# A change to a kernel

A Trainium2 kernel in Tile. Each change is traced through the code before it is run; then its result is given, and at the end why.

## The inputs

From the reference program:

~~~python
D_MODEL = 1024
BATCH = 1
SEQ = 1024
DEPTH = 1
GRID_W = 64
N_HEADS_A = 8
HEAD_DIM = 64
W_ATTN = N_HEADS_A * HEAD_DIM
WIN_H = 8
WIN_W = 16
N_BLOCKS_B = 8
BLOCK_W = 64
W_LRU = N_BLOCKS_B * BLOCK_W
CONV_W = 4
C_LRU = 8.0
SPLITS = (W_ATTN, W_ATTN, W_ATTN, W_ATTN, W_LRU, W_LRU, D_MODEL, D_MODEL)
D_IN = sum(SPLITS)
ALPHA = (2 * DEPTH) ** 0.25
BETA = (8 * DEPTH) ** -0.25
LN_EPS = 1e-5
kernel_name = "hybrid_natten_rglru_deepnorm_encoder"
_drawn_inputs = setup_inputs
def setup_inputs(seed: int = 0) -> dict:
    key = jax.random.key(seed)
    ks = jax.random.split(key, 16)
    f32 = jnp.float32
    D = D_MODEL
    x = jax.random.normal(ks[0], (BATCH, SEQ, D), f32)
    emb_ln_g = 1.0 + 0.01 * jax.random.normal(ks[1], (D,), f32)
    emb_ln_b = 0.01 * jax.random.normal(ks[2], (D,), f32)
    w_in = jax.random.normal(ks[3], (DEPTH, D, D_IN), f32) * D ** -0.5
    rpb = 0.1 * jax.random.normal(ks[4], (DEPTH, N_HEADS_A, 2 * WIN_H - 1, 2 * WIN_W - 1), f32)
    conv_w = jax.random.normal(ks[5], (DEPTH, CONV_W, W_LRU), f32) * CONV_W ** -0.5
    conv_b = 0.01 * jax.random.normal(ks[6], (DEPTH, W_LRU), f32)
    lru_gate_w = jax.random.normal(ks[7], (DEPTH, 2, 2, N_BLOCKS_B, BLOCK_W, BLOCK_W), f32) * BLOCK_W ** -0.5
    lru_gate_b = 0.01 * jax.random.normal(ks[8], (DEPTH, 2, 2, N_BLOCKS_B, BLOCK_W), f32)
    a_c = jax.random.uniform(ks[9], (DEPTH, 2, W_LRU), f32, 0.9, 0.999)
    a_base = a_c ** (1.0 / C_LRU)
    lru_lambda = jnp.log(a_base) - jnp.log1p(-a_base)
    w_branch_attn = jax.random.normal(ks[10], (DEPTH, W_ATTN, D), f32) * (W_ATTN ** -0.5) * BETA
    w_branch_lru = jax.random.normal(ks[11], (DEPTH, W_LRU, D), f32) * (W_LRU ** -0.5) * BETA
    b_merge = 0.01 * jax.random.normal(ks[12], (DEPTH, 2, D), f32)
    w_out = jax.random.normal(ks[13], (DEPTH, D, D), f32) * (D ** -0.5) * BETA
    ln_g = 1.0 + 0.01 * jax.random.normal(ks[14], (DEPTH, D), f32)
    ln_b = 0.01 * jax.random.normal(ks[15], (DEPTH, D), f32)
    return {"x": x, "emb_ln_g": emb_ln_g, "emb_ln_b": emb_ln_b, "w_in": w_in, "rpb": rpb,
            "conv_w": conv_w, "conv_b": conv_b, "lru_gate_w": lru_gate_w, "lru_gate_b": lru_gate_b,
            "lru_lambda": lru_lambda, "w_branch_attn": w_branch_attn, "w_branch_lru": w_branch_lru,
            "b_merge": b_merge, "w_out": w_out, "ln_g": ln_g, "ln_b": ln_b}
def setup_inputs(seed=0):
    import zlib
    import numpy as np
    out = dict(_drawn_inputs(seed))
    spreads = {}
    factors = {'emb_ln_g': 5.257,
     'emb_ln_b': 4.091,
     'rpb': 8.0,
     'conv_b': 5.943,
     'lru_gate_b': 64.0,
     'w_branch_attn': 3.997,
     'b_merge': 35.963,
     'ln_g': 33.115,
     'ln_b': 32.956}
    for name, (base, spread) in spreads.items():
        noise = np.random.default_rng([zlib.crc32(name.encode()), seed]).standard_normal(out[name].shape)
        drawn = base * np.exp(spread * noise) if base else spread * noise
        out[name] = __import__('jax').numpy.asarray(drawn.astype(out[name].dtype))
    for name, factor in factors.items():
        out[name] = (out[name] * factor).astype(out[name].dtype)
    return out
~~~

## The kernel

This version passes the check below. Parts that the changes do not touch are left out, as marked.

~~~python
import itertools
import math
from contextlib import ExitStack
import concourse.bass as bass
import concourse.tile as tile
from concourse import mybir
from concourse._compat import with_exitstack
from concourse.masks import make_identity
F32 = mybir.dt.float32
F32R = mybir.dt.float32r
AF = mybir.ActivationFunctionType
ALU = mybir.AluOpType
P = 128
S = 1024
D = 1024
NK = D // P
H = 8
DH = 64
GR, GC = 16, 64
NT = S // P
HALF = 512
ALPHA = 2.0 ** 0.25
EPS = 1e-5
TWICE = 4.0
C_LRU = 8.0
N_PAIR = 17
WARM = 18, 4, 6
CONV_AT = (14, 31, 52, 73)
GATE_AT = (21, 31, 42, 52, 63, 73, 84, 94)
LATE_AT = (109, 109, 110, 111, 112)
HEAD_AT = 116
LO_POOL = ("a11", "a22")
HI_POOL = ("a12", "s2", "s1", "s3", "s4")
U_PAIRS = (1, 6)
BLOCKS = (1, 0, 6, 2, 3, 4, 5, 7)
SCORES = (0, 1, 2, 5, 6, 7, 3, 4)
PV_LAG = 3
FILL = (16, 20, 20, 20, 20, 20, 20, 20, 12)
BIAS_W = 7 * P
SM_CW, SM_CB, SM_GB, SM_LAM, SM_BM, SM_N = 0, 16, 20, 36, 44, 60
HALVES = ((slice(0, 64), slice(64, P)), (slice(64, P), slice(0, 64)))
TILES = [(slice(0, GR), slice(8 * i, 8 * i + 8)) for i in range(NT)]
def near(t):
    return range(max(t - 1, 0), min(t + 2, NT))
def tiled(ap, n):
    return ap[:, n * HALF:(n + 1) * HALF].rearrange("p (j r c) -> p j r c", r=GR, c=8)
def gridded(ap, n):
    return ap.rearrange("p (r j c) -> p j r c", r=GR, c=8)[:, 4 * n:4 * n + 4]
@with_exitstack
def encoder_kernel(ctx, tc, x, gb1, gb, w_qk, w_v, w_s, w_ba, w_bb, w_gate, smalls, bias, w_out, out):
    nc = tc.nc
    V, A, G, PE, SP = nc.vector, nc.scalar, nc.gpsimd, nc.tensor, nc.sync
    def pool(name, side="left", **kw):
        return tc.alloc_tile_pool(name=name, bufs=1, side=side, reuse_waits="tile", **kw)
    ps0 = tc.alloc_tile_pool(name="ps0", bufs=4, space=bass.MemoryType.PSUM, reuse_waits="tile")
    psg = tc.alloc_tile_pool(name="psg", bufs=1, space=bass.MemoryType.PSUM, reuse_waits="tile")
    banks = [ps0]
    dram = tc.alloc_tile_pool(name="dram", bufs=1, space=bass.MemoryType.DRAM)
# ... lines 59 to 65 left out
    def bank(name):
        if turns:
            return banks[0].tile([P, HALF], F32, tag=next(turns[0]), bufs=2, name=name)
        if banks[0] is ps0:
            return ps0.tile([P, HALF], F32, tag=f"b{next(places)}", bufs=1, name=name)
        return banks[0].tile([P, HALF], F32, tag="bank", name=name)
    h_d = dram.tile([NT, P, D], F32, name="h_d")
    v_d = dram.tile([4, P, NT, 4 * DH], F32, name="v_d")
    q_d = dram.tile([H // 2, P, 2, S], F32, name="q_d")
    k_d = dram.tile([H // 2, P, 2, S], F32, name="k_d")
    rs_d = dram.tile([H, NT, P], F32, name="rs_d")
    za_d = dram.tile([4, P, S], F32, name="za_d")
    zb_d = dram.tile([4, P, S], F32, name="zb_d")
    yb_d = dram.tile([4, P, S], F32, name="yb_d")
    ga_d = dram.tile([NK, P, S], F32, name="ga_d")
    gb_d = dram.tile([NK, P, S], F32, name="gb_d")
    ident = cst.tile([P, P], F32, name="ident")
    make_identity(nc, ident[:])
    eps_t = cst.tile([P, 1], F32, name="eps_t")
    V.memset(eps_t[:], EPS)
    eps_z = cst.tile([P, 1], F32, name="eps_z")
    V.memset(eps_z[:], EPS * TWICE * TWICE)
    smh = cst.tile([P, SM_N], F32, name="smh")
    warm = cst.tile([P, 1], F32, name="warm")
    A.activation(warm[:], eps_t[:], AF.Sqrt)
    sm = cst.tile([P, SM_N], F32, name="sm")
    def pair(pl, shape, name, **kw):
        return [pl.tile(shape, F32R, name=f"{name}_{c}", **({**kw, "tag": kw["tag"] + c} if "tag" in kw else kw))
                for c in "hl"]
    B11 = pair(hb, [P, 4, HALF], "b11")
    B21 = pair(hb, [P, 4, HALF], "b21")
    B22 = pair(hb, [P, 4, HALF], "b22")
    B12 = pair(hb12, [P, 4, HALF], "b12")
    blocks = [[B11, B12], [B21, B22]]
    def lo_of(eng, lo, full, hi):
        eng.tensor_tensor(lo, full, hi.bitcast(F32), ALU.subtract)
    def mm3(o, ops, quantum=None, first=True, last=True):
        prods = [p for (lh, ll), (rh, rl) in ops for p in ((lh, rh), (ll, rh), (lh, rl))]
        for i, (a, b) in enumerate(prods):
            PE.matmul(o, a, b, start=first and i == 0, stop=last and i == len(prods) - 1,
                      skip_group_check=not (first and last))
            if quantum and i % quantum == quantum - 1:
                yield
    def run(gen):
        for _ in gen:
            pass
    OPS = ("a11", "a12", "s2", "s1", "s3", "s4", "a22")
    INTO = dict(s2="a11", s3="a11", a22="a11", s4="s1")
# ... lines 114 to 118 left out
    wv = [[wsp.tile([P, HALF], F32R, tag=t, bufs=2 if t == "a22" else 1, name=f"wv{c}{k}")
           for k, t in enumerate(v_tags[8 * c:8 * c + 8])] for c in range(2)]
    gb_t = [[wsp.tile([P, HALF], F32, tag=f"s{2 * z + c + 1}", name=f"gb{z}{c}") for c in range(2)] for z in range(2)]
    wvs = [hts[0].tile([P, 4, HALF], F32, tag="ht4" + c, name=f"wvs{c}") for c in "hl"]
    gb_row = hts[2].tile([16, P], F32, tag="ht1h", name="gb_row")
    gb_col = hts[2].tile([P, 16], F32, tag="ht1l", name="gb_col")
    zero = wsp.tile([P, P], mybir.dt.bfloat16, tag="a21", name="zero")
# ... lines 126 to 128 left out
    def qk_load(m):
        qk_s[m] = wpl.tile([P, NK, P], F32, tag="ws", bufs=1, name=f"wqk{m}_s")
        SP.dma_start(qk_s[m][:], w_qk[m])
    def qk_hi(m):
        qk_w[m] = pair(wpl, [P, NK, P], f"wqk{m}", tag="w", bufs=2)
        A.copy(qk_w[m][0][:], qk_s[m][:])
    def qk_lo(m):
        hi, lo = qk_w[m]
        lo_of(G, lo[:], qk_s.pop(m)[:], hi[:])
    def qk_prep(m):
        qk_hi(m)
        qk_lo(m)
    xs, sts = {}, {}
    def load_x(i):
        xs[i] = ln.tile([P, D], F32, tag="x", bufs=5, name=f"x{i}")
        if i < 2:
            for sl in halves:
                SP.dma_start(xs[i][:, sl], x[i][:, sl])
        else:
            SP.dma_start(xs[i][:], x[i])
    def load_wv(c):
        for part in ((0,), (1,)) if c == 0 else ((0, 1),):
            k = 2 * (c % 2) + part[0]
            SP.dma_start(wvs[c // 2][:, k:k + len(part), :], w_v[c][:, part[0]:part[-1] + 1])
    def wv_hi(k):
        A.copy(wv[0][k][:], wvs[k // 4][:, k % 4, :])
    def wv_lo(k):
        lo_of(G, wv[1][k][:], wvs[k // 4][:, k % 4, :], wv[0][k][:])
    def warm_up(n):
        for _ in range(n):
            PE.matmul(clock[:, :P], zero[:], zero[:], start=True, stop=True)
    gps = [[psg.tile([P, HALF], F32, name=f"gps{z}{c}") for c in range(2)] for z in range(2)]
    halves = [slice(c * HALF, (c + 1) * HALF) for c in range(2)]
    def gb_spread(z, c):
        for k in range(4):
            r = 8 * z + 4 * c + k
            PE.transpose(gps[z][c][:, k * P:(k + 1) * P], gb_col[:, r:r + 1].to_broadcast([P, P]), ident[:])
    def gb_copy(z, c):
        A.copy(gb_t[z][c][:], gps[z][c][:])
    def ln_stats(i):
        st, mv, e = (ln.tile([P, n], F32, tag=f"ln{n}{c}", bufs=2, name=f"ln{i}{c}")
                     for n, c in ((12, "t"), (2, "m"), (4, "e")))
        sts[i] = st, mv, e[:, 3:4], e[:, 0:3]
        sd, ve = sts[i][2:]
        for c in range(2):
            V.bn_stats(st[:, 6 * c:6 * c + 6], xs[i][:, halves[c]])
        V.bn_aggr(mv[:], st[:].rearrange("p (c s) -> p c s", c=2))
        V.tensor_scalar(ve[:, 0:1], mv[:, 1:2], EPS, -0.5, ALU.add, ALU.mult)
    def ln_root(i):
        st, mv, sd, ve = sts[i]
        A.activation(sd, mv[:, 1:2], AF.Sqrt, bias=eps_t[:])
    def ln_sums(i):
        ln_stats(i)
        ln_root(i)
    def ln_rstd(i):
        st, mv, sd, ve = sts[i]
        V.reciprocal(sd, sd)
        V.tensor_scalar(ve[:, 1:2], sd, sd, ve[:, 0:1], ALU.mult, ALU.mult)
        V.tensor_scalar(sd, ve[:, 1:2], 1.5, sd, ALU.add, ALU.mult)
    def ln_v(i, c):
        z, (st, mv, sd, ve), sl = xs[i], sts[i], halves[c]
        V.scalar_tensor_tensor(z[:, sl], z[:, sl], mv[:, 0:1], gps[0][c][:], ALU.subtract, ALU.mult)
        if c == 0:
            ln_rstd(i)
        V.scalar_tensor_tensor(z[:, sl], z[:, sl], sd, gps[1][c][:], ALU.mult, ALU.add)
    def ln_scale(i):
        z, (st, mv, sd, ve) = xs[i], sts[i]
        ln_rstd(i)
        V.tensor_scalar(ve[:, 2:3], mv[:, 0:1], -1.0, sd, ALU.mult, ALU.mult)
        A.activation(z[:], z[:], AF.Identity, bias=ve[:, 2:3], scale=sd)
    def ln_g(i):
        z = xs[i]
        for c in range(2):
            for w, op in enumerate((ALU.mult, ALU.add)):
                G.tensor_tensor(z[:, halves[c]], z[:, halves[c]], gb_t[w][c][:], op)
    def keep(i):
        SP.dma_start(h_d[i], xs[i][:])
    tps = {}
    def turn(i, kk):
        tp = tps[i, kk] = bank(f"tp{i}_{kk}")
        for k4 in range(4):
            k = 4 * kk + k4
            PE.transpose(tp[:, k4 * P:(k4 + 1) * P], xs[i][:, k * P:(k + 1) * P], ident[:])
    def ti(i):
        return slice((i % 4) * P, (i % 4 + 1) * P)
    def tp4(i, kk):
        return tps[i, kk][:].rearrange("p (k t) -> p k t", k=4)
    def turn_hi(i, kk):
        A.copy(blocks[kk][i // 4][0][:, :, ti(i)], tp4(i, kk))
    def turn_lo(i, kk):
        hi, lo = blocks[kk][i // 4]
        lo_of(V, lo[:, :, ti(i)], tp4(i, kk), hi[:, :, ti(i)])
    Ts = {}
    tt = {}
    def f(t, i):
        return t[:, :, ti(i)].bitcast(F32)
    def t_full(i):
        tag = ("a22", "a21", "a12", "a22")[i - 4]
        tt[i, 3] = wsp.tile([P, 4, P], F32, tag=tag, bufs=2 if tag == "a22" else 1, name=f"t3_{i}")[:]
        t12 = ln.tile([P, 2, 4, P], F32, tag="x", bufs=5, name=f"t12_{i}")
        tt[i, 1], tt[i, 2] = t12[:, 0], t12[:, 1]
        t1, t2, t3 = (tt[i, c] for c in (1, 2, 3))
        A.copy(t3, tp4(i, 0))
        V.tensor_tensor(t1, tp4(i, 0), f(B11[0], i), ALU.subtract)
        V.tensor_tensor(t1, t1, f(B11[1], i), ALU.subtract)
        V.tensor_tensor(t2, tp4(i, 1), t1, ALU.subtract)
        V.tensor_tensor(t3, tp4(i, 1), t3, ALU.subtract)
    def t_last(i):
        t4 = tt[i, 4] = tt[i, 2]
        V.tensor_tensor(t4, f(B21[0], i), t4, ALU.subtract)
        V.tensor_tensor(t4, t4, f(B21[1], i), ALU.add)
    def t_hi(i, *cs):
        for c in cs:
            A.copy(Ts[c][0][:, :, ti(i)], tt[i, c])
    def t_lo(i, *cs):
        for c in cs:
            lo_of(G, Ts[c][1][:, :, ti(i)], tt[i, c], Ts[c][0][:, :, ti(i)])
    vos, vn = {}, {}
    def v_part(i, kind, ks):
        if i not in vos:
            vos[i], vn[i] = bank(f"v{i}"), 0
        for k in ks:
            a = blocks[k // 4][i // 4][kind == "a"][:, k % 4, ti(i)]
            PE.matmul(vos[i][:], a, wv[kind == "w"][k][:], start=vn[i] == 0, stop=vn[i] == 23)
            vn[i] += 1
    outs = {}
    def v_hi(i):
        vs = outs["v", i] = ln.tile([P, H, 2, DH], F32R, tag="vs", bufs=2, name=f"vs{i}")
        A.copy(vs[:, :, 0, :], vos[i][:].rearrange("p (h d) -> p h d", d=DH))
    def v_lo(i):
        vs = outs["v", i]
        lo_of(V, vs[:, :, 1, :], vos.pop(i)[:].rearrange("p (h d) -> p h d", d=DH), vs[:, :, 0, :])
    def v_store(i):
        SP.dma_start(v_d[:, :, i, :].rearrange("h p c -> p h c"),
                     outs.pop(("v", i))[:].rearrange("p (h e) z d -> p h (e z d)", e=2).bitcast(F32))
    qos = {}
    def q_part(m, n, cols=slice(0, HALF)):
        if (m, n) not in qos:
            qos[m, n] = bank(f"q{m}_{n}")
        run(mm3(qos[m, n][:, cols], [([t[:, 4 * kk + k, :] for t in qk_w[m]], [t[:, k, cols] for t in blocks[kk][n]])
                                     for kk in range(2) for k in range(4)]))
    def q_hi(m, n):
        qs = outs["q", m, n] = ln.tile([P, 2, HALF], F32R, tag="vs", bufs=2, name=f"q{m}{n}")
        A.activation(qs[:, 0, :], qos[m, n][:], AF.Copy, scale=0.125)
    def q_lo(m, n):
        qs = outs["q", m, n]
        V.scalar_tensor_tensor(qs[:, 1, :], qos.pop((m, n))[:], 0.125, qs[:, 0, :].bitcast(F32), ALU.mult, ALU.subtract)
    def q_store(m, n):
        qs = outs.pop(("q", m, n))
        SP.dma_start(q_d[m][:, :, halves[n]], qs[:].bitcast(F32))
    s_a, s_w = {}, {}
    def s_load(p, *names):
        for z, o in enumerate(names if p < N_PAIR else ()):
            if p:
                t = wsp.tile([P, 4, P], F32, tag=o, bufs=2 if o == "a22" else 1, name=f"{o}_{p}f")[:]
            else:
                if z == 0:
                    place = dict(pool=ln, tag="x", bufs=5) if o == "a21" else dict(pool=wpl, tag="ws", bufs=1)
                    both = place.pop("pool").tile([P, 2, 4, P], F32, name=f"{o}_{p}f", **place)
                t = both[:, z]
            SP.dma_start(t, w_s[p, ("a11", "a21", "a12", "a22").index(o)])
            s_a[p, o] = t
    def s_sum(p, *names):
        for o in names if p < N_PAIR else ():
            a, b, op = dict(s1=("a21", "a22", ALU.add), s2=("s1", "a11", ALU.subtract),
                            s3=("a11", "a21", ALU.subtract), s4=("a12", "s2", ALU.subtract))[o]
            t = s_a[p, o] = wsp.tile([P, 4, P], F32, tag=o, name=f"{o}_{p}f")[:]
            V.tensor_tensor(t, s_a[p, a], s_a[p, b], op)
    def s_hi(p, o):
        if p < N_PAIR:
            s_w[p, o] = pair(wsp, [P, 4, P], f"w{o}_{p}", tag="w" + o)
            (G.tensor_copy if p and o in HI_POOL else A.copy)(s_w[p, o][0][:], s_a[p, o])
    def s_lo(p, o):
        if p < N_PAIR:
            hi, lo = s_w[p, o]
            lo_of(G if p and o in LO_POOL else V, lo[:], s_a[p, o], hi[:])
    K0, K1, KS, BOTH = range(4), range(4, 8), range(8), range(2)
    A.dma_start(gb_row[:], gb1.rearrange("o z (r f) -> (o z r) f", f=P))
    load_x(0)
    load_wv(0)
    load_wv(1)
    load_x(1)
    load_wv(2)
    load_wv(3)
    load_x(2)
    qk_load(0)
    load_x(3)
    load_x(4)
    SP.dma_start(sm[:], smalls)
    warm_up(WARM[0])
    PE.transpose(clock[:, 256:272], gb_row[:], ident[:16, :16])
    A.copy(gb_col[:], clock[:, 256:272])
    warm_up(WARM[1])
    for z, c in ((0, 0), (1, 0), (0, 1), (1, 1)):
        gb_spread(z, c)
    warm_up(WARM[2])
    ln_sums(0)
    wv_hi(0)
    wv_hi(1)
    ln_v(0, 0)
    turn(0, 0)
    turn_hi(0, 0)
    warm_up(WARM[2])
    v_part(0, "h", (0,))
    ln_v(0, 1)
    keep(0)
    load_x(5)
    turn(0, 1)
    wv_hi(2)
    wv_hi(3)
    turn_hi(0, 1)
    turn_lo(0, 0)
    wv_hi(4)
    wv_hi(5)
    ln_sums(1)
    turn_lo(0, 1)
    wv_hi(6)
    wv_hi(7)
    for k in KS:
        wv_lo(k)
    v_part(0, "h", (1,))
    v_part(0, "a", (0, 1))
    v_part(0, "h", (2,))
    v_part(0, "a", (2,))
    v_part(0, "w", (0,))
    v_part(0, "h", (3,))
    v_part(0, "a", (3,))
    v_part(0, "w", (1,))
    v_part(0, "h", (4, 5))
    v_part(0, "w", (2,))
    v_part(0, "a", (4, 5))
    for k in (6, 7):
        v_part(0, "h", (k,))
        v_part(0, "a", (k,))
    v_part(0, "w", (3, 4))
    ln_v(1, 0)
    ln_v(1, 1)
    keep(1)
    qk_load(1)
    load_x(6)
    turn(1, 0)
    turn_hi(1, 0)
    qk_prep(0)
    v_part(0, "w", (5,))
    v_part(1, "h", K0)
    turn(1, 1)
    turn_hi(1, 1)
    v_part(0, "w", (6,))
    ln_stats(2)
    turn_lo(1, 0)
    ln_root(2)
    for z in BOTH:
        gb_copy(z, 0)
    v_part(1, "w", K0)
    v_part(0, "w", (7,))
    v_hi(0)
    ln_scale(2)
    for z in BOTH:
        gb_copy(z, 1)
    turn_lo(1, 1)
    ln_g(2)
    v_part(1, "h", K1)
    v_part(1, "a", KS)
    v_part(1, "w", K1)
    ln_sums(3)
    q_part(0, 0, slice(0, 256))
    ln_v(3, 0)
    ln_v(3, 1)
    v_hi(1)
    qk_prep(1)
    psg.release()
    pst = tc.alloc_tile_pool(name="pst0", bufs=4, space=bass.MemoryType.PSUM, reuse_waits="tile")
    for c, pl in zip((4, 3, 1, 2), hts):
        Ts[c] = pair(pl, [P, 4, HALF], f"ht{c}", tag=f"ht{c}")
    T1, T2, T3, T4 = (Ts[c] for c in (1, 2, 3, 4))
    def turned_in(i, kk):
        banks[0] = pst
        turn(i, kk)
        turn_hi(i, kk)
        banks[0] = ps0
    def tile_in(i):
        for kk in BOTH:
            turned_in(i, kk)
    def tile_lo(i):
        for kk in BOTH:
            turn_lo(i, kk)
    def ln_next(i):
        ln_sums(i)
        ln_scale(i)
        ln_g(i)
    keep(2)
    keep(3)
    turned_in(2, 0)
    turned_in(3, 0)
    ln_sums(4)
    v_lo(0)
    v_store(0)
    turned_in(2, 1)
    turned_in(3, 1)
    ln_scale(4)
    ln_g(4)
    tile_lo(2)
    tile_lo(3)
    v_lo(1)
    v_store(1)
    load_x(7)
    ln_next(5)
    for kind in "hwa":
        v_part(2, kind, KS)
    keep(4)
    ln_next(6)
    v_hi(2)
    for kind in "hw":
        v_part(3, kind, KS)
    v_lo(2)
    v_store(2)
    keep(5)
    tile_in(4)
    tile_lo(4)
    ln_next(7)
    v_part(3, "a", KS)
    t_full(4)
    v_hi(3)
    v_lo(3)
    v_store(3)
    keep(6)
    q_part(0, 0, slice(256, HALF))
    tile_in(5)
    q_hi(0, 0)
    t_hi(4, 2, 1, 3)
    t_lo(4, 2, 1, 3)
    tile_lo(5)
    q_lo(0, 0)
    q_store(0, 0)
    keep(7)
    t_full(5)
    q_part(1, 0)
    q_hi(1, 0)
    q_lo(1, 0)
    q_store(1, 0)
    t_hi(5, 2, 1, 3)
    t_lo(5, 2, 1, 3)
    for kind in "hwa":
        v_part(4, kind, KS)
    tile_in(6)
    v_hi(4)
    tile_lo(6)
    v_lo(4)
    v_store(4)
    t_full(6)
    t_hi(6, 2, 1, 3)
    t_lo(6, 2, 1, 3)
    for kind in "hwa":
        v_part(5, kind, KS)
    s_load(0, "a11", "a12")
    tile_in(7)
    v_hi(5)
    tile_lo(7)
    v_lo(5)
    v_store(5)
    t_full(7)
    t_hi(7, 2, 1, 3)
    t_lo(7, 2, 1, 3)
    s_load(0, "a21", "a22")
    s_load(1, "a21")
    for kind in "hwa":
        v_part(6, kind, KS)
    v_hi(6)
    v_lo(6)
    v_store(6)
    s_load(1, "a12")
    s_sum(0, "s1", "s2", "s3", "s4")
    for kind in "hwa":
        v_part(7, kind, KS)
    v_hi(7)
    v_lo(7)
    v_store(7)
    s_load(1, "a11")
    for o in OPS[:3]:
        s_hi(0, o)
        s_lo(0, o)
    q_part(0, 1)
    for o in OPS[3:5]:
        s_hi(0, o)
        s_lo(0, o)
    q_hi(0, 1)
    q_lo(0, 1)
    q_store(0, 1)
    s_load(1, "a22")
    q_part(1, 1)
    for o in OPS[5:]:
        s_hi(0, o)
        s_lo(0, o)
    t_last(4)
    q_hi(1, 1)
    t_hi(4, 4)
    t_last(5)
    q_lo(1, 1)
    q_store(1, 1)
    for i in (5, 6, 7):
        if i > 5:
            t_last(i)
        t_hi(i, 4)
    for i in (7, 4, 5, 6):
        t_lo(i, 4)
    for pl in (ln, wpl, hb12, pst, ps0):
        pl.release()
    psd = tc.alloc_tile_pool(name="psd", bufs=1, space=bass.MemoryType.PSUM, reuse_waits="tile")
    banks[0] = tc.alloc_tile_pool(name="ps6", bufs=6, space=bass.MemoryType.PSUM, reuse_waits="tile")
    ev = pool("ev", "right")
    lru = pool("lru", "right")
    sp = lru.tile([P, 8], F32, name="sp")
    nsp = lru.tile([P, 8], F32, name="nsp")
    t0, t1, t2 = (lru.tile([P, 8], F32, name=f"sp{c}") for c in range(3))
    lam = sm[:, SM_LAM:SM_LAM + 8]
    def decay_rates():
        V.tensor_scalar(smh[:], sm[:], 0.5, None, ALU.mult)
        V.tensor_scalar(t0[:], lam, -1.0, None, ALU.mult)
        V.tensor_tensor(t0[:], lam, t0[:], ALU.min)
        A.activation(t0[:], t0[:], AF.Exp)
        yield
        V.tensor_scalar(t1[:], t0[:], 2.0, None, ALU.add)
        V.reciprocal(t1[:], t1[:])
        V.tensor_tensor(t0[:], t0[:], t1[:], ALU.mult)
        V.tensor_tensor(t1[:], t0[:], t0[:], ALU.mult)
        V.tensor_scalar(t2[:], t1[:], 1.0 / 21.0, 1.0 / 19.0, ALU.mult, ALU.add)
        yield
        for n in (17, 15, 13, 11, 9, 7, 5, 3, 1):
            V.tensor_tensor(t2[:], t2[:], t1[:], ALU.mult)
            V.tensor_scalar(t2[:], t2[:], 1.0 / n, None, ALU.add)
            if n in (13, 7, 1):
                yield
        V.tensor_tensor(t2[:], t2[:], t0[:], ALU.mult)
        V.tensor_scalar(t0[:], lam, -1.0, 0.0, ALU.mult, ALU.max)
        V.scalar_tensor_tensor(t0[:], t2[:], 2.0, t0[:], ALU.mult, ALU.add)
        V.tensor_scalar(sp[:], t0[:], C_LRU, None, ALU.mult)
        V.tensor_scalar(nsp[:], t0[:], -C_LRU, None, ALU.mult)
        yield
    ups, ucs, hsum = {}, {}, {}
    def take_u(m0):
        for m in (m0, m0 + 1):
            up = lru.tile([P, S + 3], F32, tag="up", bufs=2, name=f"up{m}")
            V.memset(up[:, 0:2], 0.0)
            V.memset(up[:, S + 2:S + 3], 0.0)
            ups[m] = up
        def consume(mi, n, add, o):
            dst = gridded(ups[m0 + mi][:, 2:2 + S], n)
            if add is None:
                A.copy(dst, tiled(o[:], 0))
            else:
                V.tensor_tensor(dst, tiled(add[:], 0), tiled(o[:], 0), ALU.add)
            return []
        return consume
    def take_zg(dst, m0, name, col=None):
        def consume(mi, n, add, o, c=None):
            c = o if c is None else c
            if add is not None:
                V.tensor_tensor(c[:], add[:], o[:], ALU.add)
            z = ev.tile([P, HALF], F32, tag="z", bufs=5, name=f"{name}{m0}{mi}{n}")
            def squash():
                bias = {} if col is None else dict(bias=smh[:, col + m0 + mi:col + m0 + mi + 1])
                A.activation(z[:], c[:], AF.Tanh, scale=0.5, **bias)
            def store():
                if col is None:
                    V.scalar_tensor_tensor(z[:], z[:], 1.0, c[:], ALU.add, ALU.mult)
                SP.dma_start(dst[m0 + mi][:, n * HALF:(n + 1) * HALF], z[:])
            return [squash, store]
        return consume
    def take_q():
        def consume(mi, n, add, o, c=None):
            c = o if c is None else c
            if add is not None:
                V.tensor_tensor(c[:], add[:], o[:], ALU.add)
            t = lru.tile([P, 2, HALF], F32R, tag=("us0", "r", "i", "us1")[2 * mi + n], name=f"q2{mi}{n}")
            def high():
                A.activation(t[:, 0, :], c[:], AF.Copy, scale=0.125)
            def store():
                V.scalar_tensor_tensor(t[:, 1, :], c[:], 0.125, t[:, 0, :].bitcast(F32), ALU.mult, ALU.subtract)
                SP.dma_start(q_d[2 + mi][:, :, halves[n]], t[:].bitcast(F32))
            return [high, store]
        return consume
    def take_k(m0):
        def consume(mi, n, add, o, c=None):
# ... lines 612 to 615 left out
            t = lru.tile([P, w], F32R, tag=tag, bufs=2, name=f"k{m0}{mi}{n}")
            hi, lo = t[:, :HALF], t[:, HALF:S]
            def high():
                A.copy(hi, c[:])
            def store():
                lo_of(V, lo, c[:], hi)
                SP.dma_start(k_d[m0 + mi][:, :, halves[n]], t[:, :S].rearrange("p (z f) -> p z f", z=2).bitcast(F32))
# ... lines 623 to 625 left out
    def at(slot, pos, f):
        todo.setdefault((slot, pos), []).append(f)
    def conv_stage(t, slot):
        cw = SM_CW + 4 * t
        def begin():
            uc = lru.tile([P, S], F32, tag="uc", bufs=2, name=f"uc{t}")
            gs = ev.tile([P, 4, P], F32, tag="z", bufs=5, name=f"gw{t}")
            SP.dma_start(gs[:], w_gate[t])
            ucs[t] = [uc, [None, None], None, gs]
            A.activation(uc[:], ups[t][:, 0:S], AF.Identity, bias=sm[:, SM_CB + t:SM_CB + t + 1], scale=sm[:, cw:cw + 1])
        def tap(j):
            uc = ucs[t][0]
            V.scalar_tensor_tensor(uc[:], ups[t][:, j:j + S], sm[:, cw + j:cw + j + 1], uc[:], ALU.mult, ALU.add)
        def split(b):
            uc, us = ucs[t][:2]
            own, other = HALVES[b]
            us[b] = lru.tile([P, S], F32R, tag=f"us{b}", name=f"us{t}_{b}")
            A.copy(us[b][own], uc[own])
        def split_lo(b):
            uc, us = ucs[t][:2]
            own, other = HALVES[b]
            lo_of(V, us[b][other], uc[own], us[b][own])
        def weights():
            gw = ucs[t][2] = pair(lru, [P, 4, P], f"gw{t}", tag="gw")
            A.copy(gw[0][:], ucs[t][3][:])
        def weights_lo():
            hi, lo = ucs[t][2]
            lo_of(G, lo[:], ucs[t][3][:], hi[:])
# ... lines 654 to 662 left out
    def gate_stage(t, d, slot):
        g = {}
        def gates(b):
            uc, us, gw, _ = ucs[t]
            if b == 0:
                for c in "ria":
                    g[c] = lru.tile([P, S], F32, tag=c, name=f"{c}{t}_{d}")
            o = psd.tile([P, 2, HALF], F32, tag="gates", name=f"g{t}{d}{b}")
            for n in range(2):
                for z, w in enumerate(gw):
                    PE.matmul(o[:, n, :], w[:, 2 * d + b, :], us[b][:, n * HALF:(n + 1) * HALF], start=z == 0, stop=z == 1)
            g["o"] = o[:].rearrange("p n f -> p (n f)")
        def sigmoid(b, c):
            own, other = HALVES[b]
            src = own if c == "r" else other
            col = SM_GB + (d * 2 + b) * 4 + t
            A.activation(g[c][own], g["o"][src], AF.Sigmoid, bias=sm[src, col:col + 1])
        def gated_input():
            G.tensor_tensor(g["i"][:], g["i"][:], ucs[t][0][:], ALU.mult)
        def decay():
            A.activation(g["a"][:], g["r"][:], AF.Exp, scale=nsp[:, d * 4 + t:d * 4 + t + 1])
        def growth():
            w = g["w"] = lru.tile([P, S], F32, tag="wh", bufs=2, name=f"w{t}_{d}")
            A.activation(w[:], g["r"][:], AF.Tanh, scale=sp[:, d * 4 + t:d * 4 + t + 1])
        def square():
            A.activation(g["r"][:], g["a"][:], AF.Square)
        def left():
            V.scalar_tensor_tensor(g["w"][:], g["r"][:], 1.0, g["w"][:], ALU.add, ALU.mult)
        def root():
            A.activation(g["w"][:], g["w"][:], AF.Sqrt)
        def tables():
            A.activation(warm[:], eps_t[:], AF.Sigmoid)
        def inputs():
            first = S - 1 if d else 0
            V.memset(g["w"][:, first:first + 1], 1.0)
            G.tensor_tensor(g["w"][:], g["i"][:], g["w"][:], ALU.mult)
        def scan():
            st = -1 if d else 1
            w = g["w"]
            V.tensor_tensor_scan(w[:, ::st], g["a"][:, ::st], w[:, ::st], 0.0, ALU.mult, ALU.add)
            if d == 0:
                hsum[t] = w
        def fetch():
            for n in range(2):
                zs = g["out", n] = ev.tile([P, HALF], F32, tag="z", bufs=5, name=f"zs{t}_{n}")
                SP.dma_start(zs[:], zb_d[t][:, n * HALF:(n + 1) * HALF])
        def total():
            V.tensor_tensor(hsum[t][:], g["w"][:], hsum[t][:], ALU.add)
        def gated(n):
            zs = g["out", n]
            V.tensor_tensor(tiled(zs[:], 0), gridded(hsum[t][:], n), tiled(zs[:], 0), ALU.mult)
            SP.dma_start(yb_d[t][:, n * HALF:(n + 1) * HALF], zs[:])
# ... lines 715 to 733 left out
    def late_pools():
        lru.release()
        late["wb"] = pool("wb", "right")
        late["ybp"] = pool("ybp", "right")
        late["yb"] = pair(late["ybp"], [P, 4, S], "yb")
        b_load(1, 0)
    def yb_load(t):
        SP.dma_start(late["yb"][1][:, t, :].bitcast(F32), yb_d[t])
    def yb_hi(t):
        hi, lo = late["yb"]
        A.copy(hi[:, t, :], lo[:, t, :].bitcast(F32))
    def yb_lo(t):
        hi, lo = late["yb"]
        lo_of(V, lo[:, t, :], lo[:, t, :].bitcast(F32), hi[:, t, :])
    def b_load(which, j):
        if j < NK:
            st = b_w[which, j] = ev.tile([P, 4, P], F32, tag="z", bufs=5, name=f"wb{which}{j}")
            SP.dma_start(st[:], (w_ba, w_bb)[which][j])
    def b_split(which, j, eng=None):
        if j < NK:
            st = b_w[which, j]
            hi, lo = b_w[which, j] = pair(late["wb"], [P, 4, P], f"wb{which}{j}", tag="wb", bufs=2)
            if eng is A:
                A.copy(hi[:], st[:])
            else:
                G.tensor_copy(hi[:], st[:])
            lo_of(G, lo[:], st[:], hi[:])
    def head_pool():
        for _ in range(2):
            hts.pop().release()
        late["hd"] = pool("hd", "right")
    def head_start():
        late["hd0"] = pool("hd0", "right")
        load_q(0)
    def load_q(h):
        hd = late["hd" if h % 2 else "hd0"]
        q = hd.tile([P, S], F32R, tag="qs", name=f"qs{h}")
        bt = hd.tile([P, BIAS_W], F32, tag="bias", name=f"bias{h}")
        SP.dma_start(q[:].bitcast(F32), q_d[h // 2][HALVES[h % 2][0]].rearrange("p z s -> (p z) s"))
        SP.dma_start(bt[:], bias[h])
        heads[h] = q, bt
    def load_k(h):
        k = late["hd"].tile([P, 2, S], F32R, tag="ks", bufs=2, name=f"ks{h}")
        SP.dma_start(k[:].rearrange("p z s -> p (z s)").bitcast(F32),
                     k_d[h // 2][HALVES[h % 2][0]].rearrange("p z s -> p (z s)").unsqueeze(1).to_broadcast([DH, 2, 2 * S]))
        heads[h] = heads[h][0], k, heads[h][1]
    def load_head(h):
        if h < H:
            load_q(h)
            load_k(h)
    def gates_a(j):
        return lambda: take_zg(ga_d, 2 * j, "ga", SM_BM)
    def gates_b(j):
        return lambda: take_zg(gb_d, 2 * j, "gb", SM_BM + 8)
# ... lines 788 to 809 left out
    RHS = dict(a11=B11, s2=T2, s3=T3, s1=T1, a12=B21, a22=T4, s4=B22)
    ue, ub, takers = {}, {}, {}
    def evacuate(p, k):
# ... lines 813 to 815 left out
        def u(c):
            ue[c] = ev.tile([P, HALF], F32, tag=f"u{c}", name=f"u{c}_{p}")
            return ue[c][:]
        x = bk["a11"]
        if k == 0:
            A.copy(u(1), x[:])
        elif k == 1:
            return take(0, 0, ue[1], bk["a12"])
        elif k == 2:
            A.copy(u(2), x[:])
        elif k == 3:
            A.copy(u(3), bk["s1"][:])
        elif k == 4:
            return take(1, 1, ue[3], x, **({} if p in U_PAIRS else dict(c=bank(f"c22_{p}"))))
# ... lines 830 to 834 left out
    def product(p, k):
        o = OPS[k]
        into = INTO.get(o, o)
        if into == o:
            ub[p][o] = bank(f"{o}_{p}")
        run(mm3(ub[p][into][:], [([t[:, c, :] for t in s_w[p, o]], [t[:, c, :] for t in RHS[o]]) for c in range(4)],
                first=into == o, last=o in ("a12", "s4", "a22")))
    mt = {}
    def g_load(which, j, n, **kw):
        if j < NK:
            g = mt[which, j, n] = ev.tile([P, HALF], F32, name=f"g{which}{j}{n}", **(kw or dict(tag="z", bufs=5)))
            SP.dma_start(g[:], (ga_d, gb_d)[which][j][:, n * HALF:(n + 1) * HALF])
    def b_group(which, j, n, y, o, ks=range(4)):
        yield from mm3(o[:], [([t[:, k, :] for t in b_w[which, j]], [t[k, n][:] if which == 0 else t[:, k, halves[n]] for t in y])
                              for k in ks],
                       quantum=1, first=ks[0] == 0, last=ks[-1] == 3)
    def b_gate(which, j, n, o):
        sl = slice(n * HALF, (n + 1) * HALF)
        g = mt.pop((which, j, n))
        if which == 1:
            m1 = late["m", j, n] = late["mp"].tile([P, HALF], F32, tag=f"m{j}{n}", name=f"m1{j}{n}")
            V.scalar_tensor_tensor(m1[:], g[:], 1.0, o[:], ALU.add, ALU.mult)
        else:
            V.scalar_tensor_tensor(o[:], g[:], 1.0, o[:], ALU.add, ALU.mult)
# ... lines 859 to 906 left out
    pst = tc.alloc_tile_pool(name="pst", bufs=1, space=bass.MemoryType.PSUM, reuse_waits="tile")
    yb = late["yb"]
    yap = pool("yap")
    ya = [{(k, n): yap.tile([P, HALF], F32R, tag=f"y{z}{k}{n}", name=f"ya{z}{k}{n}") for k in range(4) for n in BOTH}
          for z in BOTH]
    at0 = pool("at0")
    acc = [pst.tile([P, HALF], F32, tag=f"acc{g}", name=f"acc{g}") for g in range(2)]
    probs = [[at0.tile([P, P * len(near(t))], F32, name=f"p{z}_{t}") for t in range(NT)] for z in range(2)]
# ... lines 915 to 920 left out
    def load_v(hp):
        if hp < 4:
            vvs[hp] = at0.tile([P, NT, 2, 2 * DH], F32R, tag="vv", bufs=2, name=f"vv{hp}")
            SP.dma_start(vvs[hp][:].rearrange("p b e c -> p b (e c)").bitcast(F32), v_d[hp])
    def score(h, t):
        q, k, _ = heads[h]
        keys = slice(near(t).start * P, near(t).stop * P)
        o = scs[h, t] = pst.tile([P, HALF], F32, tag="s", bufs=2, name=f"s{h}_{t}")
        for z in range(2):
            PE.matmul(o[:, :P * len(near(t))], q[:, t * P:(t + 1) * P], k[:, z, keys], start=z == 0, stop=z == 1)
    def biased(h, t):
        w = P * len(near(t))
        b0 = 0 if t == 0 else 5 * P if t == NT - 1 else 2 * P
        if h not in sums:
            sums[h] = [at0.tile([P, NT], F32, tag=f"sum{c}", bufs=2, name=f"sum{c}{h}") for c in "ms"]
        o = scs.pop((h, t))
        s = scs[h, t] = at0.tile([P, 3 * P], F32, tag="sc", bufs=2, name=f"sc{h}_{t}")
        V.tensor_tensor_reduce(s[:, :w], o[:, :w], heads[h][2][:, b0:b0 + w], -1.0, 3.0e38, ALU.add, ALU.min,
                               accum_out=sums[h][0][:, t:t + 1])
    def exped(h, t):
        w = P * len(near(t))
        A.activation(probs[h % 2][t][:], scs.pop((h, t))[:, :w], AF.Exp, bias=sums[h][0][:, t:t + 1], scale=-1.0,
                     accum_out=sums[h][1][:, t:t + 1])
    def turned(h, b):
        tp = tps[h, b] = pst.tile([P, HALF], F32, tag="tp", bufs=2, name=f"pt{h}_{b}")
        for n, t in enumerate(near(b)):
            z = near(t).index(b)
            PE.transpose(tp[:, n * P:(n + 1) * P], probs[h % 2][t][:, z * P:(z + 1) * P], ident[:])
    def span(b):
        a = P if b in (4, 6) else 0
        return slice(a, a + P * len(near(b)))
    def turned_hi(h, b):
        pt = pts[h, b] = wide[b] if b in wide else pair(at0, [P, 3 * P], f"pt{h}_{b}", tag="pt", bufs=3)
        A.copy(pt[0][:, span(b)], tps[h, b][:, :P * len(near(b))])
    def turned_lo(h, b):
        pt = pts[h, b]
        lo_of(V, pt[1][:, span(b)], tps.pop((h, b))[:, :P * len(near(b))], pt[0][:, span(b)])
    def values(h, b):
        lo, hi = P * near(b).start, P * near(b).stop
        for z, pt in enumerate(pts.pop((h, b))):
            if b in (1, 6) and z == 0:
                cuts = [(b // 4, 0, 0, HALF)]
            elif b in (3, 4):
                cuts = [(0, 256, 0, 256), (1, 0, 256, 256)]
            else:
                cuts = [(b // 4, lo % HALF, P if b == 6 else 0, hi - lo)]
            for g, d, a, w in cuts:
                PE.matmul(acc[g][:, d:d + w], vvs[h // 2][:, b, h % 2, :], pt[:, a:a + w],
                          start=b in (1, 6) and z == 0, stop=z == 1 and b == (4, 7)[g])
    def finish_a(h, g):
        rsb["t", g] = ev.tile([P, HALF], F32, tag=f"u{1 + g}", name=f"pvt{h}_{g}")
        A.copy(rsb["t", g][0:64], acc[g][64:128, :])
    def finish_v(h, g):
        hp, e = divmod(h, 2)
        if hp not in attns:
            attns[hp] = at0.tile([P, S], F32, tag="attn", name=f"attn{hp}")
        V.tensor_tensor(attns[hp][64 * e:64 * e + 64, g * HALF:(g + 1) * HALF], acc[g][0:64, :], rsb["t", g][0:64], ALU.add)
    def sums_inverted(h):
        V.reciprocal(sums[h][1][:], sums[h][1][:])
    def sums_turned(h, tp):
        sums[h].append(tp)
        PE.transpose(tp[0:NT, 3 * P:], sums[h][1][:], ident[:])
    def sums_out(h):
        r = at0.tile([NT, P], F32, tag="rs", bufs=2, name=f"rs{h}")
        A.copy(r[:], sums[h][2][0:NT, 3 * P:])
        SP.dma_start(rs_d[h], r[:])
    def sums_in(h):
        hp, e = divmod(h, 2)
        if e == 0:
            rsb[hp] = at0.tile([P, S], F32, tag="rsb", name=f"rsb{hp}")
        row = rs_d[h].rearrange("t q -> (t q)").rearrange("(o f) -> o f", o=1)
        SP.dma_start(rsb[hp][64 * e:64 * e + 64, :], row.broadcast_to([64, S]))
    def load_za(hp):
        gates[hp] = at0.tile([P, S], F32, tag="za", name=f"za{hp}")
        SP.dma_start(gates[hp][:], za_d[hp])
    def gate(hp, n):
        G.tensor_tensor(gates[hp][:, halves[n]], gates[hp][:, halves[n]], rsb[hp][:, halves[n]], ALU.mult)
    def gated(h, n):
        hp = h // 2
        at_, (hi, lo) = attns[hp][:, halves[n]], [t[hp, n][:] for t in ya]
        G.tensor_tensor(at_, at_, gates[hp][:, halves[n]], ALU.mult)
        G.tensor_copy(hi, at_)
        lo_of(G, lo, at_, hi)
    def last_half(g):
        h, hp = H - 1, H // 2 - 1
        def product(n):
            at_ = attns[hp][:, halves[n]]
            V.tensor_tensor(at_, at_, gates[hp][:, halves[n]], ALU.mult)
            A.copy(ya[0][hp, n][:], at_)
        def low(n):
            lo_of(V, ya[1][hp, n][:], attns[hp][:, halves[n]], ya[0][hp, n][:])
        if g == 0:
            return [lambda: finish_a(h, 0), lambda: finish_v(h, 0)]
        return [lambda: (finish_a(h, 1), product(0)), lambda: (finish_v(h, 1), low(0)), lambda: (product(1), low(1))]
    pending = []
    def filler():
        for j in range(1, NK):
            after = (1, j + 1) if j + 1 < NK else (0, 0)
            if j > 1:
                b_load(*after)
            for n in range(2):
                g_load(1, j + 1, n)
                o = pst.tile([P, HALF], F32, tag="mb", bufs=2, name=f"mb1{j}{n}")
                yield from b_group(1, j, n, yb, o)
                pending.append(lambda j=j, n=n, o=o: b_gate(1, j, n, o))
                if n == 0:
                    pending.append(lambda after=after: b_split(*after))
# ... lines 1028 to 1030 left out
    for unit in range(-NT, H * NT + PV_LAG):
        h, c = divmod(unit, NT)
        before, b = divmod(unit - 1, NT)
# ... lines 1034 to 1080 left out
        if unit == H * NT:
# ... lines 1082 to 1085 left out
            def w_load(o, c):
                k, n = ("b11", "b12", "b21", "b22").index(o) // 2 * 4 + c, int(o[2]) - 1
                t = raw[o, c] = wop.tile([P, HALF], F32, tag=f"{o}{c}", name=f"w{o}_{c}")
                SP.dma_start(t[:], w_out[k * P:(k + 1) * P, halves[n]])
# ... lines 1090 to 1098 left out
    def job(slot, f, *args):
        jobs.setdefault(slot, []).append(lambda: f(*args))
    RING = ("mb", "mb", "s", "tp", "acc0", "s", "tp", "acc1")
    def ring(slot, name):
        tag = RING[slot % 8]
        return pst.tile([P, HALF], F32, tag=tag, bufs=1 if tag[0] == "a" else 2, name=name)
    def place(key, pl, tag, kind=F32R, **kw):
        return pl.tile([P, HALF], kind, tag=tag, name="".join(map(str, key)), **kw)
    def high(o, c, src, pl, tag, **kw):
        t = hi[o, c] = place((o, "h", c), pl, tag, **kw)
        A.copy(t[:], src)
    def low(o, c, src, pl, tag, eng=V):
        t = lo[o, c] = place((o, "l", c), pl, tag)
        lo_of(eng, t[:], src, hi[o, c][:])
    def minus(out_, a, b, eng=V):
        eng.tensor_tensor(out_, a, b, ALU.subtract)
    def merge(slot):
        j, n = divmod(slot, 2)
        c, o, m = j % 4, got[slot], late["m", j, n]
        b_gate(0, j, n, o)
        dst = m if j < 4 and n else o
        V.tensor_tensor(dst[:], o[:], m[:], ALU.add)
    def split(slot):
        j, n = divmod(slot, 2)
        c, o, m = j % 4, got[slot], late["m", j, n]
        if n == 0:
            name = ("a11", "a12")[j // 4]
            high(name, c, o[:], ap, f"{name}h{c}")
            A.copy(m[:], o[:])
        elif j >= 4:
            high("a22", c, o[:], late["mp"], f"m{j}1")
    def split_lo(slot):
        j, n = divmod(slot, 2)
        c = j % 4
        if j < 4 and n:
            t = raw["s3", c] = place(("s3", c), ap, f"s3l{c}", F32)
            minus(t[:], late["m", c, 0][:], late["m", c, 1][:], G)
            return
        name = (("a11",), ("a12", "a22"))[j // 4][n]
        if name == "a12":
            low(name, c, late["m", j, 0][:], ap, f"{name}l{c}", G)
        else:
            low(name, c, got[slot][:], ap, f"{name}l{c}")
    def second(c, o):
        V.tensor_tensor(late["m", c, 1][:], late["m", c, 1][:], o[:], ALU.add)
        minus(o[:], o[:], raw["s3", c][:])
        high("s2", c, o[:], late["mp"], f"m{c}0")
    def fourth(c, o):
        low("s2", c, o[:], ap, f"s2l{c}")
        minus(o[:], late["m", c + 4, 0][:], o[:])
        high("s4", c, o[:], late["mp"], f"m{c + 4}0")
    def fourth_lo(c, o):
        low("s4", c, o[:], wop, f"s4l{c}")
# ... lines 1152 to 1165 left out
    def t1(c):
        t = raw["t1", c] = place(("t1", c), wop, f"t1{c}", F32)
        minus(t[:], raw["b12", c][:], raw["b11", c][:], G)
    def t2(c):
        t = raw["t2", c] = place(("t2", c), yap, f"y0{c}1", F32)
        minus(t[:], raw["b22", c][:], raw["t1", c][:], G)
    def t3(c):
        t = raw["t3", c] = raw["b12", c]
        minus(t[:], raw["b22", c][:], t[:], G)
    def t4(c):
        t = raw["t4", c] = raw["b21", c]
        minus(t[:], t[:], raw["t2", c][:])
    def w_high(o, c, pl, tag, **kw):
        high(o, c, raw[o, c][:], pl, tag, **kw)
    spare, homes = [(wop, "spare")], {}
    def w_low(o, c, full, *home):
        homes[o, c] = spare.pop()
        spare.append(home)
        low(o, c, full[:], *homes[o, c], G)
    def z_load(p, r, n, pl, tag, **kw):
        z = zs[p, r, n] = pl.tile([P, HALF], F32, tag=tag, name=f"z{p}{r}{n}", **kw)
        SP.dma_start(z[:], h_d[p + 4 * r][:, halves[n]])
    def gb_load(c, n):
        t = gbs[c, n] = late["wb"].tile([P, HALF], F32, tag="wb" + "hl"[c], bufs=2, name=f"gb{c}{n}")
        SP.dma_start(t[:], gb[n][:, c, :])
# ... lines 1191 to 1226 left out
    def small(name, n, tag, bufs):
        return zp.tile([P, n], F32, tag=tag, bufs=bufs, name=name)
    def seen(p, r, n, src):
        pieces = [slice(0, 256), slice(256, HALF)] if (p, r) == (3, 1) else [slice(0, HALF)]
        if (p, r) not in stats:
            stats[p, r] = small(f"st{p}{r}", 12 * len(pieces), f"st{len(pieces)}", 7)
        st = stats[p, r]
        for c, part in enumerate(pieces):
            c += n * len(pieces)
            V.bn_stats(st[:, 6 * c:6 * c + 6], src[:, part])
# ... lines 1237 to 1253 left out
    def mean_var(p, r):
        mv = small(f"mv{p}{r}", 2, "mv", 2)
        V.bn_aggr(mv[:], stats[p, r][:].rearrange("p (c s) -> p c s", s=6))
        return mv
    late_pieces = slice(0, 256), slice(256, HALF)
    def last_piece(c):
        part, o = late_pieces[c], late["y", c]
        V.tensor_tensor(banksW[3][:, part], zs[3, 1, 0][:, part], o[:, :256], ALU.add)
        for _ in range(3):
            yield
        V.bn_stats(stats[3, 1][:, 6 * c:6 * c + 6], banksW[3][:, part])
    def finished(p, r):
        mv = mean_var(p, r)
        sd, ve = newton(mv, f"{p}{r}", last_piece(0) if (p, r) == (2, 1) else iter(()), A)
        A.activation(ve[:, 1:2], ve[:, 2:3], AF.Copy, scale=sd[:])
        def normal(dst, n, part=slice(0, HALF)):
            A.activation(dst[:, part], zs[p, r, n][:, part], AF.Identity, bias=ve[:, 1:2], scale=sd[:])
        def scaled_on(n, *ops, part=slice(0, HALF)):
            z = zs[p, r, n][:, part]
            for c in ops:
                G.tensor_tensor(z, z, gbs[c, n][:, part], (ALU.mult, ALU.add)[c])
        def stored(n):
            SP.dma_start(out[p + 4 * r][:, halves[n]], zs[p, r, n][:])
        if (p, r) == (2, 1):
# ... lines 1278 to 1282 left out
            def right_half():
                normal(zs[p, r, 1], 1, slice(0, 384))
                normal(banksW[p], 1, slice(384, HALF))
                scaled_on(1, 0, 1, part=slice(0, 384))
            def right_rest():
                finish(p, r, slice(384, HALF))
                stored(1)
            late["right"] = right_half, right_rest
# ... lines 1291 to 1298 left out
    IN_BANK = {(0, 0): 33, (1, 0): 34, (0, 1): 37}
    def finish(p, r, part=slice(0, HALF)):
        w, z = banksW[p][:, part], zs[p, r, 1][:, part]
        V.tensor_tensor(w, w, gbs[0, 1][:, part], ALU.mult)
        V.tensor_tensor(z, w, gbs[1, 1][:, part], ALU.add)
    def finished_in_bank(p, r):
        finish(p, r)
        z = zs[p, r, 1]
        SP.dma_start(out[p + 4 * r][:, halves[1]], z[:])
    for (p, r), slot in IN_BANK.items():
        job(slot, finished_in_bank, p, r)
    def begun(z, o):
        V.scalar_tensor_tensor(z[:], z[:], ALPHA * TWICE, o[:], ALU.mult, ALU.add)
    def added(z, o):
        V.tensor_tensor(z[:], z[:], o[:], ALU.add)
    def first(p):
        begun(zs[p, 0, 0], banksX[p])
    def upper_left(p):
        added(zs[p, 0, 0], banksW[p])
        seen(p, 0, 0, zs[p, 0, 0])
    def upper_right(p):
        added(zs[p, 0, 1], banksW[p])
        seen(p, 0, 1, zs[p, 0, 1])
        finished(p, 0)
    def lower_right(p):
        if p < 3:
            added(zs[p, 1, 1], banksX[p])
            seen(p, 1, 1, zs[p, 1, 1])
            return
        x = banksX[p]
        begun(zs[p, 1, 0], x)
        V.tensor_tensor(x[:], zs[p, 1, 1][:], x[:], ALU.add)
        seen(p, 1, 1, x)
    def lower_left(p):
        begun(zs[p, 1, 0], banksX[p])
        seen(p, 1, 0, zs[p, 1, 0])
        finished(p, 1)
    FIRST = [("a11", "b11"), ("a12", "b21"), ("s2", "t2")]
    REST = [("s1", 0), ("s1", 1), ("s4", 0), ("s4", 1), ("s1", 2), ("s3", 0), ("s4", 2), ("a22", 0), ("s1", 3), ("s3", 1),
            ("s4", 3), ("a22", 1), ("s3", 2), ("s3", 3), ("a22", 2), ("a22", 3)]
    OTHER = dict(s1="t1", s4="b22", s3="t3", a22="t4")
    plan = [(a, b, p) for a, b in FIRST for p in range(4)] + [(a, OTHER[a], p) for a, p in REST]
    EVAC = dict(a11=first, a12=upper_left, s2=lambda p: begun(zs[p, 0, 1], banksX[p]),
                s1=lambda p: begun(zs[p, 1, 1], banksW[p]), s4=upper_right, s3=lower_right, a22=lower_left)
    for n, (a, b, p) in enumerate(plan[:-1]):
        jobs.setdefault(17 + n, []).insert(0, lambda a=a, p=p: EVAC[a](p))
    def o_product(a, b, p, o, cols=slice(0, HALF), **kw):
        rows = slice(p * P, (p + 1) * P)
        run(mm3(o, [((hi[a, c][:, rows], lo[a, c][:, rows]), (hi[b, c][:, cols], lo[b, c][:, cols])) for c in range(4)],
                **kw))
    def last_product(c):
        late["y", c] = ring(c, f"y{c}")
        o_product("a22", "t4", 3, late["y", c][:, :256], late_pieces[c])
    for slot in range(16 + len(plan)):
# ... lines 1353 to 1359 left out
        if slot == 16:
            zp = pool("zp")
            eps_h = zp.tile([P, 1], F32, name="eps_h")
# ... lines 1363 to 1391 left out
    p, x, w = 3, banksX[3], banksW[3]
    pieces = [(0, slice(0, 256)), (0, slice(256, HALF)), (1, slice(0, HALF))]
    mv = mean_var(p, 1)
    def scaled():
        late["right"][0]()
        for n, part in pieces:
            o = (w, x)[n][:, part]
            V.scalar_tensor_tensor(o, o, mv[:, 0:1], gbs[0, n][:, part], ALU.subtract, ALU.mult)
            yield
# ... lines 1401 to 1409 left out
def _bias_layout():
# ... lines 1411 to 1413 left out
    R = np.arange(GR)[:, None, None, None, None]
# ... lines 1415 to 1424 left out
def kernel(**inputs):
# ... lines 1426 to 1468 left out
    for name, a in args.items():
        a = np.ascontiguousarray(a)
        arrays[f"in_{name}_dram"] = a
        aps.append(nc.dram_tensor(f"in_{name}_dram", a.shape, mybir.dt.from_np(a.dtype), kind="ExternalInput").ap())
    o = nc.dram_tensor("out_0_dram", (NT, P, D), F32, kind="ExternalOutput").ap()
# ... lines 1474 to 1483 left out
~~~

## The check

Each version is built for the chip and then run in the instruction-level simulator with its race detector on. The run must end, and the outputs must be finite and agree with the reference within bounds. A version can fail by a data race, a semaphore race, a deadlock, NaN or inf, wrong values, a read of memory that it has not written, or a refusal by the build. The simulator fills memory that was never written with NaN and refuses most reads of bytes that still belong to an earlier tile. Tile gives a tile its slot at its first write; tiles of one tag take their slots in the order in which the code first writes them, while other ready work may be reordered; a deadlock over slots is found when the kernel is built. The race detector takes semaphore waits and drains, with what follows from them, as order. Queue order serves between TensorE's matmuls and transposes, except in the row-tile case below; on another engine it does not order a compute instruction's write after an earlier compute instruction's read, whatever the distance. It also counts as data races, when nothing orders them, two engines on one PSUM bank and 32-partition quadrant, reads included; two matmuls from different row tiles of one tiling mode into one bank and quadrant; and two Pool instructions in which different Q7 cores both read or both write the same 16 partitions, the cores being counted from each operand's start partition. A wait on an engine's compute instruction covers its earlier compute instructions. Most reads of SBUF or PSUM bytes last written under another tensor's name are refused, padding included.

## Change 1, to the kernel above

~~~diff
--- before.py
+++ after.py
@@ -327,9 +327,12 @@
     wv_hi(1)
     ln_v(0, 0)
     turn(0, 0)
-    turn_hi(0, 0)
-    warm_up(WARM[2])
-    v_part(0, "h", (0,))
+    for ks in (slice(0, 2), slice(2, 4)):
+        A.copy(B11[0][:, ks, ti(0)], tp4(0, 0)[:, ks])
+    warm_up(2)
+    wv_lo(0)
+    v_part(0, "h", (0, 1))
+    v_part(0, "w", (0,))
     ln_v(0, 1)
     keep(0)
     load_x(5)
@@ -344,23 +347,21 @@
     turn_lo(0, 1)
     wv_hi(6)
     wv_hi(7)
-    for k in KS:
+    for k in KS[1:]:
         wv_lo(k)
-    v_part(0, "h", (1,))
-    v_part(0, "a", (0, 1))
     v_part(0, "h", (2,))
-    v_part(0, "a", (2,))
-    v_part(0, "w", (0,))
+    v_part(0, "a", (0, 1, 2))
     v_part(0, "h", (3,))
+    v_part(0, "w", (1,))
     v_part(0, "a", (3,))
-    v_part(0, "w", (1,))
-    v_part(0, "h", (4, 5))
+    v_part(0, "h", (4,))
     v_part(0, "w", (2,))
+    v_part(0, "h", (5,))
     v_part(0, "a", (4, 5))
-    for k in (6, 7):
-        v_part(0, "h", (k,))
-        v_part(0, "a", (k,))
-    v_part(0, "w", (3, 4))
+    v_part(0, "w", (3,))
+    v_part(0, "h", (6,))
+    v_part(0, "a", (6,))
+    v_part(0, "h", (7,))
     ln_v(1, 0)
     ln_v(1, 1)
     keep(1)
@@ -369,7 +370,8 @@
     turn(1, 0)
     turn_hi(1, 0)
     qk_prep(0)
-    v_part(0, "w", (5,))
+    v_part(0, "a", (7,))
+    v_part(0, "w", (4, 5))
     v_part(1, "h", K0)
     turn(1, 1)
     turn_hi(1, 1)
@@ -380,14 +382,14 @@
     for z in BOTH:
         gb_copy(z, 0)
     v_part(1, "w", K0)
-    v_part(0, "w", (7,))
-    v_hi(0)
     ln_scale(2)
     for z in BOTH:
         gb_copy(z, 1)
     turn_lo(1, 1)
     ln_g(2)
     v_part(1, "h", K1)
+    v_part(0, "w", (7,))
+    v_hi(0)
     v_part(1, "a", KS)
     v_part(1, "w", K1)
     ln_sums(3)
~~~

### Trace

1. The hunks in order.
 - Hunk 1: `turn_hi(0, 0)` becomes two `A.copy` into `B11[0]`, k-slices 0:2 and 2:4, from bank `tp0_0`. `warm_up(WARM[2])` becomes `warm_up(2)`. `wv_lo(0)` moves up. `v_part(0, "h", (0, 1))` and `v_part(0, "w", (0,))` write bank `v0`.
 - Hunk 2: the loop runs over `KS[1:]`, and the `v0` products are reordered.
 - Hunk 3: `a` 7 and `w` 4, 5 are issued after `qk_prep(0)`.
 - Hunk 4: `w` 7 and `v_hi(0)` move behind `v_part(1, "h", K1)`. They touch bank `v0` and the ln tag `vs`.

2. The split copy. `tp4(0, 0)` is `tps[0, 0]` viewed as [128, 4, 128], and `[:, ks]` gives [128, 2, 128]. The destination `B11[0][:, ks, ti(0)]` with `ti(0)` = 0:128 is also [128, 2, 128]. `turn_hi(0, 0)` wrote `blocks[0][0][0][:, :, 0:128]`, and `blocks[0][0]` is `B11`, so this is the same tile. Slices 0:2 and 2:4 cover all four k. ScalarE may read PSUM, and the output to SBUF keeps the F32R kind it had. All four transposes are written by `turn(0, 0)` before it. The bytes match those of the old copy.

3. Does the loop name `ks` disturb a closure? `v_part` and `b_group` take `ks` as a parameter of their own, and no printed helper reads a free `ks`. `KS[1:]` is `range(8)[1:]`, that is 1 to 7. With the earlier `wv_lo(0)` all eight low halves are still written once each. A second write of `wv[1][0]` does not occur.

4. Operands of the early products.
 - `v_part(0, "h", (0, 1))` reads `B11[0][:, 0]` and `[:, 1]`, both from the first copy, and `wv[0][0]`, `wv[0][1]`, from `wv_hi(0)` and `wv_hi(1)` above `ln_v(0, 0)`.
 - `wv_lo(0)` reads `wvs[0][:, 0, :]`, loaded by the first DMA of `load_wv(0)` (k = 0), and `wv[0][0]`. It writes `wv[1][0]` on GpSimd, with only SBUF operands, which the Trainium skill permits (only PSUM is barred to it).
 - `v_part(0, "w", (0,))` reads `blocks[0][0][False]`, which is `B11[0]`, and `wv[1][0]`. The writer stands above it in the code.
 Every read has its writer earlier under the same name, and the semaphores for these edges are derived by the framework from tile accesses. No NaN source appears.

5. Could `wv_lo(0)` ahead of `wv_hi(2)` upset a tag? `v_tags` is in left-out lines. The wv tiles are all read up to `v_part(7, ...)`, so no two of them can wait for one another's slot in any order; each must own a slot, with `a22` having two. The order of first writes among wv tiles therefore does not decide a wait. The tile `zero` has tag `a21`. Were a wv tile on `a21`, its write would wait on warm-up matmuls, and the last `warm_up(2)` precedes `wv_lo(0)` in code. Beyond that, `t_full(6)` and `s_load(1, "a21")` write `a21` before `v_part(7)`, so wv is not there. No cycle over SBUF slots follows.

6. Count the group of `v0`, since `start` is at `vn` = 0 and `stop` at 23.
 - Before `ln_v(1, 0)`: h0, h1, w0 (3); h2, a0, a1, a2 (7); h3, w1, a3 (10); h4, w2, h5 (13); a4, a5, w3 (16); h6, a6, h7 (19).
 - Then a7, w4, w5 (22), the unchanged w6 (23), and w7 (24).
 Matmul 24 has `vn` = 23, so `stop` falls on w7. h, a and w each hold k = 0 to 7 once. The sum has the same 24 terms; only the fp32 order differs, which is rounding-sized.

7. Readiness of the reordered terms. a0 to a3 read `B11[1]` from `turn_lo(0, 0)`. a4 to a7 read `B12[1]` from `turn_lo(0, 1)`. Both stand before h2 in the code. h4 to h7 read `B12[0]` from `turn_hi(0, 1)`, and `wv[0][4..7]` come from `wv_hi(4)` to `wv_hi(7)`, also earlier. w1 to w7 come from the shortened loop. `turn_lo(0, 0)` subtracts all of `hi[:, :, 0:128]`, so it depends on both halves of the split copy; VectorE thus reads bank `tp0_0` only after ScalarE has finished there. That closes the bank conflict between the two readers.

8. Does the `bank` iterator shift? Tiles are requested at `turn(0, 0)`, the first `v_part(0, ...)`, `turn(0, 1)`, `turn(1, 0)`, the first `v_part(1, ...)`, `turn(1, 1)`, then `q_part`. The same order holds before and after, so every tile draws the same `b` tag. The zero region of a starting matmul is one bank and its quadrants. `v0` stays open while `v1` starts, but each has a whole bank as its own tile, so `v1`'s start does not clear the bits of `v0`.

9. Can the later `v_hi(0)` lock a slot? `v0` is released by `v_lo(0)`, which pops it after `ln_sums(4)` and has not moved. So the bank's last accessor stands where it stood. The `vs` tag with `bufs=2` is first written by `v_hi(0)`, then by `v_hi(1)` after `ln_sums(3)` and `ln_v(3, ...)`, the same order. `v_hi(0)` reads `vos[0]` after w7, the closing matmul directly above it, so it sees no partial sum.

10. Does moving w7 and `v_hi(0)` form a cycle through the queues? On TensorE, `v_part(1, "h", K1)` now precedes w7 and needs `turn_hi(1, 1)`, which lies on ScalarE well before. On ScalarE, `v_hi(0)` comes after the activation of `ln_scale(2)` and the `gb_copy(z, 1)` pair. Those need `xs[2]`, its statistics and `gps`, none of which derives from `v0`. `ln_g(2)` on GpSimd needs the `gb_copy` results and not `v_hi(0)`. All these waits point backwards in code.

11. Shorter warm-up. `warm_up(2)` issues two matmuls with `start=True, stop=True` to `clock[:, :P]`. `gb_col` was copied from `clock[:, 256:272]` earlier, and nothing printed reads the warm-up output. The count alters only timing.

12. The weighing. No fault was found. The riskiest new access is the early `v_part(0, "w", (0,))` on `wv[1][0]`, closed by `wv_lo(0)` above it with its source from `load_wv(0)`. Next is the group length of `v0`, closed by the count of 24 with w7 last before `v_hi(0)`. The unseen `v_tags` and `places` leave a small remainder, since creation order and last accessors are unchanged. The forecast is a pass.

Verdict before the run: it passes the check (chance of passing: 95 in 100).

### Result

The version passed the check. It also gave the right result on a Trainium2 chip.

## Why change 1 passed

A near version read memory that it had not written, or went out of bounds:

~~~text
RuntimeError: Attempt to read data for sbuf tensor wv10_136 (id: 28) accessed memory that's uninitialized
~~~

From that version to this one:

~~~diff
--- before.py
+++ after.py
@@ -331,4 +331,5 @@
         A.copy(B11[0][:, ks, ti(0)], tp4(0, 0)[:, ks])
     warm_up(2)
+    wv_lo(0)
     v_part(0, "h", (0, 1))
     v_part(0, "w", (0,))
@@ -347,5 +348,5 @@
     wv_hi(6)
     wv_hi(7)
-    for k in KS:
+    for k in KS[1:]:
         wv_lo(k)
     v_part(0, "h", (2,))
~~~

The place where the change could most easily break is `v_part(0, "w", (0,))`, which now runs early. For kind `"w"` the code reads `wv[kind == "w"][k]`, so k = 0 reads `wv[1][0]`. The only printed writer of that tile is `lo_of(G, wv[1][k][:], ...)` in `wv_lo(k)`. The version places `wv_lo(0)` before the product. Its own sources exist by then: `wvs[0][:, 0, :]` from `load_wv(0)` and `wv[0][0]` from `wv_hi(0)`. The loop over `KS[1:]` writes the other seven low halves before `w` 1 is reached.

The near version lacked that early call and kept `for k in KS:` after the product. Its matmul was therefore traced with no earlier write to depend on, and the run stopped with "sbuf tensor wv10_136 ... uninitialized". `wv10` is the name `f"wv{c}{k}"` gives at c = 1, k = 0, exactly that tile.

The rule comes from the message and the check: a matmul's read must follow a write of those bytes under the same name. The near version shows that a writer placed later in the code does not serve. The other moves are safe because all 24 products of `v0` remain, with the writers of their operands earlier in the code, `w` 7 last and `v_hi(0)` after it.

The trace in hindsight. The forecast was right. Step 4 decided it: it named `wv[1][0]`, its single writer and that writer's sources, and the near version's message names the same tile. Step 6 recounts correctly as 3, 7, 10, 13, 16, 19, 22, 23, 24, so `stop` at 23 falls on `w` 7. Step 9 is right that `v_lo(0)` pops `v0` after `ln_sums(4)`. Step 7 is false in a name: `blocks[1][0]` is `B21`, not `B12`, so a4 to a7 read `B21[1]` and h4 to h7 read `B21[0]`; the writers it names, `turn_lo(0, 1)` and `turn_hi(0, 1)`, fill that same pair, so its conclusion holds. Step 5 is false in a detail: `t_full(6)` writes tag `a12`, and it is `t_full(5)` that writes `a21`, also before `v_part(7)`. Step 5 infers tag ownership although `v_tags` is left out, and step 8 could not see `places`; the pass settles both doubts for the build and the simulator.

To carry over. When one product of an accumulation is pulled ahead of a preparation loop, find the call that writes that exact operand tile, high or low half, and check that it stands earlier in the code and that its own sources do too.
